# Finer-grained start of the K/V prologue: split first loads, half-slot high/low splits, and a reordered opening matmul sequence

A Trainium2 kernel in raw Bass, reviewed for correctness before it was run.

## The reference

~~~python
import jax, jax.numpy as jnp
from jax import lax
import numpy as np
D_MODEL = 2048
BATCH = 1
SEQ = 512
DEPTH = 1
BLOCK = 128
ROPE_THETA = 10000.0
LN_EPS = 1e-5
A_HEADS = 16
A_KV_HEADS = 2
A_GROUP = A_HEADS // A_KV_HEADS
A_HEAD_DIM = 64
A_WINDOW = 128
A_WIDTH = A_HEADS * A_HEAD_DIM
A_KV_WIDTH = A_KV_HEADS * A_HEAD_DIM
B_PATTERNS = ((128, 1), (512, 4), (2048, 16))
B_N_GROUPS = len(B_PATTERNS)
B_HEADS_PER_GROUP = 4
B_HEAD_DIM = 128
B_GROUP_WIDTH = B_HEADS_PER_GROUP * B_HEAD_DIM
B_QKV_WIDTH = B_N_GROUPS * B_GROUP_WIDTH
B_OUT_WIDTH = B_GROUP_WIDTH
N_BRANCHES = 2
IN_SIZES = (A_WIDTH, A_KV_WIDTH, A_KV_WIDTH, A_WIDTH,
            B_QKV_WIDTH, B_QKV_WIDTH, B_QKV_WIDTH, B_OUT_WIDTH,
            D_MODEL, D_MODEL)
D_IN = sum(IN_SIZES)
IN_OFFSETS = tuple(int(o) for o in np.cumsum(IN_SIZES)[:-1])
DN_ALPHA = float((2 * DEPTH) ** 0.25)
DN_BETA = float((8 * DEPTH) ** -0.25)
kernel_name = "hybrid_swa_sink_dilated_gated_deepnorm"
def apply_rope(t, positions):
    half = t.shape[-1] // 2
    inv_freq = ROPE_THETA ** (-jnp.arange(half, dtype=jnp.float32) / half)
    ang = positions.astype(jnp.float32)[..., None] * inv_freq
    cos = jnp.cos(ang)[:, :, None, :]
    sin = jnp.sin(ang)[:, :, None, :]
    t1 = t[..., :half].astype(jnp.float32)
    t2 = t[..., half:].astype(jnp.float32)
    out = jnp.concatenate([t1 * cos - t2 * sin, t2 * cos + t1 * sin], axis=-1)
    return out.astype(t.dtype)
def pad_seq(t):
    pad = (-t.shape[1]) % BLOCK
    return jnp.pad(t, [(0, 0), (0, pad)] + [(0, 0)] * (t.ndim - 2))
def banded_attention(q, k, v, max_dist, sink=None):
    n, L, kvh, g, dh = q.shape
    nb = L // BLOCK
    qb = q.reshape(n, nb, BLOCK, kvh, g, dh)
    kb = k.reshape(n, nb, BLOCK, kvh, dh)
    vb = v.reshape(n, nb, BLOCK, kvh, dh)
    zero_blk = ((0, 0), (1, 0), (0, 0), (0, 0), (0, 0))
    kk = jnp.concatenate([jnp.pad(kb, zero_blk)[:, :-1], kb], axis=2)
    vv = jnp.concatenate([jnp.pad(vb, zero_blk)[:, :-1], vb], axis=2)
    s = jnp.einsum('ncqhgd,nckhd->nchgqk', qb, kk,
                   preferred_element_type=jnp.float32) * (dh ** -0.5)
    q_idx = jnp.arange(BLOCK)[:, None] + BLOCK
    k_idx = jnp.arange(2 * BLOCK)[None, :]
    dist = q_idx - k_idx
    band = (dist >= 0) & (dist <= max_dist)
    key_pos = jnp.arange(nb)[:, None] * BLOCK - BLOCK + jnp.arange(2 * BLOCK)[None, :]
    mask = band[None] & (key_pos >= 0)[:, None, :]
    s = jnp.where(mask[None, :, None, None], s, -jnp.inf)
    m = jnp.max(s, axis=-1)
    if sink is not None:
        sk = sink.astype(jnp.float32)[None, None, :, :, None]
        m = jnp.maximum(m, sk)
    p = jnp.exp(s - m[..., None])
    denom = jnp.sum(p, axis=-1)
    if sink is not None:
        denom = denom + jnp.exp(sk - m)
    o = jnp.einsum('nchgqk,nckhd->ncqhgd', p, vv.astype(jnp.float32))
    denom_t = denom.transpose(0, 1, 4, 2, 3)
    o = o / denom_t[..., None]
    lse = (m.transpose(0, 1, 4, 2, 3) + jnp.log(denom_t)).reshape(n, L, kvh, g)
    return o.reshape(n, L, kvh, g, dh), lse
def dilated_group(q, k, v, window, dilation):
    bn, s_len, h, dh = q.shape
    L = s_len // dilation
    def to_sub(t):
        return t.reshape(bn, L, dilation, h, dh).transpose(0, 2, 1, 3, 4).reshape(bn * dilation, L, h, dh)
    qs, ks, vs = pad_seq(to_sub(q)), pad_seq(to_sub(k)), pad_seq(to_sub(v))
    o, lse = banded_attention(qs[:, :, :, None, :], ks, vs, window // dilation)
    o = o[:, :L, :, 0].reshape(bn, dilation, L, h, dh).transpose(0, 2, 1, 3, 4).reshape(bn, s_len, h, dh)
    lse = lse[:, :L, :, 0].reshape(bn, dilation, L, h).transpose(0, 2, 1, 3).reshape(bn, s_len, h)
    return o, lse
def layer_norm(z, g, b):
    z = z.astype(jnp.float32)
    mu = jnp.mean(z, axis=-1, keepdims=True)
    var = jnp.mean(jnp.square(z - mu), axis=-1, keepdims=True)
    return (z - mu) * lax.rsqrt(var + LN_EPS) * g.astype(jnp.float32) + b.astype(jnp.float32)
def hybrid_layer(x, positions, w_in, b_gate, sinks, w_pa, w_pb, w_out, ln_g, ln_b):
    bn, s_len, _ = x.shape
    h = jnp.einsum('bsd,de->bse', x, w_in)
    (qa, ka, va, gate_a, qb, kb, vb, gate_b, mg_a, mg_b) = jnp.split(h, IN_OFFSETS, axis=-1)
    qa = apply_rope(qa.reshape(bn, s_len, A_HEADS, A_HEAD_DIM), positions)
    ka = apply_rope(ka.reshape(bn, s_len, A_KV_HEADS, A_HEAD_DIM), positions)
    va = va.reshape(bn, s_len, A_KV_HEADS, A_HEAD_DIM)
    qa = qa.reshape(bn, s_len, A_KV_HEADS, A_GROUP, A_HEAD_DIM)
    o_a, _ = banded_attention(pad_seq(qa), pad_seq(ka), pad_seq(va), A_WINDOW - 1,
                              sink=sinks.reshape(A_KV_HEADS, A_GROUP))
    o_a = o_a[:, :s_len].reshape(bn, s_len, A_WIDTH)
    n_b = B_N_GROUPS * B_HEADS_PER_GROUP
    qb = apply_rope(qb.reshape(bn, s_len, n_b, B_HEAD_DIM), positions)
    kb = apply_rope(kb.reshape(bn, s_len, n_b, B_HEAD_DIM), positions)
    vb = vb.reshape(bn, s_len, n_b, B_HEAD_DIM)
    outs, lses = [], []
    for gi, (window, dilation) in enumerate(B_PATTERNS):
        sl = slice(gi * B_HEADS_PER_GROUP, (gi + 1) * B_HEADS_PER_GROUP)
        o_g, lse_g = dilated_group(qb[:, :, sl], kb[:, :, sl], vb[:, :, sl], window, dilation)
        outs.append(o_g)
        lses.append(lse_g)
    wts = jax.nn.softmax(jnp.stack(lses, axis=0), axis=0)
    o_b = jnp.sum(wts[..., None] * jnp.stack(outs, axis=0), axis=0).reshape(bn, s_len, B_OUT_WIDTH)
    y_a = jnp.einsum('bse,ed->bsd', (o_a * jax.nn.silu(gate_a.astype(jnp.float32))).astype(x.dtype), w_pa)
    y_b = jnp.einsum('bse,ed->bsd', (o_b * jax.nn.silu(gate_b.astype(jnp.float32))).astype(x.dtype), w_pb)
    merged = jax.nn.sigmoid(mg_a + b_gate[0]) * y_a + jax.nn.sigmoid(mg_b + b_gate[1]) * y_b
    sub = jnp.einsum('bsd,de->bse', merged, w_out)
    out = layer_norm(DN_ALPHA * x.astype(jnp.float32) + sub.astype(jnp.float32), ln_g, ln_b)
    return out.astype(x.dtype)
def setup_inputs(seed: int = 0) -> dict:
    key = jax.random.key(seed)
    ks = jax.random.split(key, 10)
    x = jax.random.normal(ks[0], (BATCH, SEQ, D_MODEL), jnp.float32)
    positions = jnp.broadcast_to(jnp.arange(SEQ, dtype=jnp.int32)[None, :], (BATCH, SEQ))
    col_scale = np.concatenate([
        np.full((n,), DN_BETA if i in (2, 6) else 1.0, np.float32) for i, n in enumerate(IN_SIZES)])
    w_in = (jax.random.normal(ks[1], (DEPTH, D_MODEL, D_IN), jnp.float32)
            * (D_MODEL ** -0.5) * jnp.asarray(col_scale))
    b_gate = 0.01 * jax.random.normal(ks[2], (DEPTH, N_BRANCHES, D_MODEL), jnp.float32)
    sinks = 0.5 * jax.random.normal(ks[3], (DEPTH, A_HEADS), jnp.float32)
    w_pa = jax.random.normal(ks[4], (DEPTH, A_WIDTH, D_MODEL), jnp.float32) * (A_WIDTH ** -0.5) * DN_BETA
    w_pb = jax.random.normal(ks[5], (DEPTH, B_OUT_WIDTH, D_MODEL), jnp.float32) * (B_OUT_WIDTH ** -0.5) * DN_BETA
    w_out = jax.random.normal(ks[6], (DEPTH, D_MODEL, D_MODEL), jnp.float32) * (D_MODEL ** -0.5) * DN_BETA
    ln_g = 1.0 + 0.02 * jax.random.normal(ks[7], (DEPTH, D_MODEL), jnp.float32)
    ln_b = 0.02 * jax.random.normal(ks[8], (DEPTH, D_MODEL), jnp.float32)
    return {"x": x, "positions": positions, "w_in": w_in, "b_gate": b_gate, "sinks": sinks,
            "w_pa": w_pa, "w_pb": w_pb, "w_out": w_out, "ln_g": ln_g, "ln_b": ln_b}
def reference(x, positions, w_in, b_gate, sinks, w_pa, w_pb, w_out, ln_g, ln_b):
    for layer in range(DEPTH):
        x = hybrid_layer(x, positions, w_in[layer], b_gate[layer], sinks[layer], w_pa[layer],
                         w_pb[layer], w_out[layer], ln_g[layer], ln_b[layer])
    return x
_drawn_inputs = setup_inputs
def setup_inputs(seed=0):
    import zlib
    import numpy as np
    out = dict(_drawn_inputs(seed))
    spreads = {}
    factors = {'w_in': 3.684,
     'b_gate': 27.455,
     'sinks': 37.309,
     'w_pa': 5.534,
     'w_pb': 6.467,
     'w_out': 4.201,
     'ln_g': 7.989,
     'ln_b': 8.087}
    for name, (base, spread) in spreads.items():
        noise = np.random.default_rng([zlib.crc32(name.encode()), seed]).standard_normal(out[name].shape)
        drawn = base * np.exp(spread * noise) if base else spread * noise
        out[name] = __import__('jax').numpy.asarray(drawn.astype(out[name].dtype))
    for name, factor in factors.items():
        out[name] = (out[name] * factor).astype(out[name].dtype)
    return out
~~~

## The kernel before

This version passed the check below.

Parts that the change does not touch are left out, as marked.

~~~python
from contextlib import ExitStack
import concourse.bass as bass
from concourse import mybir
F32 = mybir.dt.float32
F32R = mybir.dt.float32r
I32 = mybir.dt.int32
ALU = mybir.AluOpType
ACT = mybir.ActivationFunctionType
P = 128
SEQ = 512
D = 2048
NR = 4
KT = D // P
A_HEADS, A_KV, A_DH = 16, 2, 64
B_GROUPS, B_HEADS, B_DH = 3, 4, 128
A_WIDTH = A_HEADS * A_DH
KV_WIDTH = A_KV * A_DH
GW = B_HEADS * B_DH
QA = 0
KA = QA + A_WIDTH
GA = KA + 2 * KV_WIDTH
QB = GA + A_WIDTH
KB = QB + B_GROUPS * GW
VB = KB + B_GROUPS * GW
GB = VB + B_GROUPS * GW
MG = GB + GW
ALPHA = 2.0 ** 0.25
EPS = 1e-5
A_SCALE = A_DH ** -0.5
B_SCALE = B_DH ** -0.5
MASKED = -1.0e30
RING = 4
LOADS = 4
SLOT = 1024
PRO_JOBS = 12
A_ITERS, A_JOBS, A_UNITS = 4, 8, 8
B_JOBS, B_UNITS = 24, 4
M_ITERS, M_JOBS = 8, 12
O_UNITS, O_JOBS = 2, 56
HALF = KT // 2
QUAD = D // 2
WARM_UP = 40
AHEAD = 2
MIX_STEPS = 6
def parts_b(m):
    for d in range(2):
        unit = 2 * (m % 2) + d
        for n in range(2):
            if m < 2 or unit or n:
                yield 2 * d + n, unit, (2 * P if m < 2 else 0) + n * P
SUMS, SUMS_APART = 18, 3
def job_a(i): return i * A_JOBS + PRO_JOBS
def job_b(h): return h * B_JOBS + (PRO_JOBS + A_ITERS * A_JOBS)
def job_m(n): return n * M_JOBS + (PRO_JOBS + A_ITERS * A_JOBS + B_HEADS * B_JOBS)
JOB_O = PRO_JOBS + A_ITERS * A_JOBS + B_HEADS * B_JOBS + M_ITERS * M_JOBS
def fills_a(bank, i): return i
def fills_b(bank, h): return h * (3 if bank < 3 else 2) + fills_a(bank, A_ITERS)
# ... lines 58 to 62 left out
def unit_b(h): return h * B_UNITS + A_ITERS * A_UNITS
def stages(starts, usual, first=None):
    plan = {}
    for k, name in ((0, "normalise"), (2, "values"), (1, "turn_probs"), (3, "scores")):
# ... lines 67 to 70 left out
A_PLAN = stages([u * 3 for u in range(A_UNITS)], (2, 3, 5), (3, 5, 6))
# ... lines 72 to 82 left out
B_PLAN = head_stages(1, 2, 3, 10, 11, 12, 14, 16, 18, 20, 28)
B_PLAN_MERGE = head_stages(0, 1, 1, 5, 5, 6, 7, 7, 8, 9, 13)
# ... lines 85 to 93 left out
A_BLOCKS = list(groups([(8, (0, 1, 2, 3))]))
B_BLOCKS = list(groups([(8, (0, 1, 2)), (8, (3, 0, 1, 2), (0, 1, 2, 3)), (8, (0, 1, 2, 3))]))
ROPE_PLAN = {g + 1: (b[1], b[3]) for g, b in enumerate(B_BLOCKS) if b[5] and b[1] < 2 and b[3] < 3}
ROPE_PLAN_FIRST = {g + ((4, 3, 2)[b[3]] if b[1] == 0 else 1): (b[1], b[3])
                   for g, b in enumerate(B_BLOCKS) if b[5] and b[1] < 2 and b[3] < 3}
M_BLOCKS = list(groups([(4, (0, 1)), (4, (2, 3)), (2, (0, 1)), (2, (2, 3))], 1))
P1, P6, P7, P5, P4, P2, P3 = range(7)
FIRST_JOB = (0, 16)
QUARTER_JOB = (32, 36)
LAST_JOB = (40, 48)
BANKS = {P1: (0, 1), P6: (2, 3), P7: (4, 5), P5: (6, 7), P2: (0, 1), P3: (2, 3)}
POOL_LOW = (0, 1, 16, 17, 18, 32, 33, 34, 35, 44, 46, 50, 52, 53)
LN_ROWS = (2, 3, 0, 1)
END_HIGH = (17, 19, 21, 23, 25, 27)
TOGETHER = 6
LN_SPLIT = (D, 1024, 896, 1408)
LN_FIRST = 1024
# ... lines 111 to 135 left out
O_STEPS = list(o_steps())
def build(nc, xT, x, pos, w_in, gate_bias, sinks, w_pa, w_pb, w_out, ln_g, ln_b, rope_rows, mask_a_in, mask_b_in, out):
    with ExitStack() as ctx:
        base = (nc.sbuf_base + 63) // 64 * 64
        fence = ctx.enter_context(nc.sbuf_tensor("arena", [P, (nc.sbuf_usable_end - base - 64) // 4], F32))
# ... lines 141 to 151 left out
        def sem(name):
            return ctx.enter_context(nc.semaphore(name))
# ... lines 154 to 209 left out
        sink_scaled = sb("sink_scaled", [P, A_HEADS])
        negmax = sb("negmax", [P, 2, 2])
        denom, rdenom = sb("denom", [P, 2, 2]), sb("rdenom", [P, 2, 2])
        stats = sb("stats", [P, NR, 4, 6])
        variance, root, correction = sb("variance", [P, NR]), sb("root", [P, NR]), sb("correction", [P, NR])
        meanvar, rstd, shift = sb("meanvar", [P, NR, 2]), sb("rstd", [P, NR]), sb("shift", [P, NR])
        acc = [ctx.enter_context(nc.psum_tensor(f"acc{b}", [P, SEQ], F32)) for b in range(4)]
        ps_scores = ctx.enter_context(nc.psum_tensor("ps_scores", [P, 2 * SEQ], F32))
        ps_turn = ctx.enter_context(nc.psum_tensor("ps_turn", [P, SEQ], F32))
        ps_out = ctx.enter_context(nc.psum_tensor("ps_out", [P, SEQ], F32))
        banks = [acc[0][:], acc[1][:], acc[2][:], acc[3][:], ps_scores[:, 0:SEQ], ps_scores[:, SEQ:2 * SEQ], ps_turn[:], ps_out[:]]
        q_left = nc.dram_tensor("q_left", (O_UNITS, HALF, P, 4 * SEQ), F32).ap()
        q_four = nc.dram_tensor("q_four", (O_UNITS, HALF, P, SEQ), F32).ap()
        raw_in = [sem(f"raw_in{s}") for s in range(RING)]
        first_in = [sem(f"first_in{n}") for n in range(PRO_JOBS)]
        x_lo_done, kv_full, k_read = sem("x_lo_done"), sem("kv_full"), sem("k_read")
        hi_done, lo_done, slot_used = sem("hi_done"), sem("lo_done"), sem("slot_used")
        full, free = [sem(f"full{b}") for b in range(8)], [sem(f"free{b}") for b in range(8)]
        small_in, mask_b_in_sem, row_in, store = sem("small_in"), sem("mask_b_loaded"), sem("row_in"), sem("store")
        x_in = [sem(f"x_in{r}") for r in range(NR)]
        pos_in = sem("pos_in")
        ident_step, table_step, table_arg, table_done = sem("ident_step"), sem("table_step"), sem("table_arg"), sem("table_done")
        sink_step, sink_set = sem("sink_step"), sem("sink_set")
        swapped, rope_parts, rope_done = sem("swapped"), sem("rope_parts"), sem("rope_done")
        v_out, v_turned, v_hi_ready, v_a_ready = sem("v_out"), sem("v_turned"), sem("v_hi_ready"), sem("v_a_ready")
        k_split, q_hi_done, q_ready = sem("k_split"), sem("q_hi_done"), sem("q_ready")
        sig_ready, rows_copied = sem("sig_ready"), sem("rows_copied")
        scores_ready, scores_seen, negmax_ready = sem("scores_ready"), sem("scores_seen"), sem("negmax_ready")
        probs_ready, probsT_psum, probsT_ready = sem("probs_ready"), sem("probsT_psum"), sem("probsT_ready")
        probsT_rest, recip_ready, normalised = sem("probsT_rest"), sem("recip_ready"), sem("normalised")
        out_psum, out_gated = sem("out_psum"), sem("out_gated")
# ... lines 241 to 273 left out
        def low_ready(engine, q):
            if q < 0:
                engine.wait_ge(lo_done, JOB_O + q + (1 - PRO_JOBS + 4))
            elif q in POOL_LOW:
                engine.wait_ge(lo_done, JOB_O + (1 - PRO_JOBS + 4) + POOL_LOW.index(q))
            else:
                engine.wait_ge(lo_done_dve, sum(n not in POOL_LOW for n in range(q + 1)))
# ... lines 281 to 286 left out
        def _(sp):
            def job(n, first, off, pieces):
                slot = off % RING
                loads = reversed(list(pieces(raw[:, slot, :])))
                if not first:
                    sp.wait_ge(lo_done, n + (off - RING + 1 - PRO_JOBS + 4))
                for dst, src in loads:
                    sp.dma_start(dst, src).then_inc(raw_in[slot], 16)
            def wait_split(n):
                m, part = divmod(n, 3)
                if part == 0:
                    sp.wait_ge(lo_done, m + 1)
                else:
                    sp.wait_ge(x_lo_done, 2 * m + part)
            def halves(dst, src):
                return [(dst[h:h + P // 2], src[h:h + P // 2]) for h in (0, P // 2)]
# ... lines 303 to 329 left out
                                   w_in_v[:, 4 * q + k, MG + D * g:MG + D * (g + 1)][:, cols])
                        elif g == 2:
                            yield t[:, 256 * k:256 * k + 256], w_pa_v[:, 4 * q + k, cols]
                        elif k < 2:
                            yield from halves(t[:, 256 * k:256 * k + 256], w_pb_v[:, 2 * q + k, cols])
                return pieces
            def load_o(q):
                if q < QUARTER_JOB[0]:
                    n, (k, h) = q // 16, divmod(q % 16, 2)
                    return q_left[n, k, :, 2 * SEQ * h:2 * SEQ * h + 2 * SEQ]
                if q < LAST_JOB[0]:
                    n, m = divmod(q - QUARTER_JOB[0], 4)
                    return q_four[n, 2 * m:2 * m + 2].rearrange("e p c -> p e c")
                n, k = divmod(q - LAST_JOB[0], 8)
                return w_out_v[:, HALF + k, QUAD * n:QUAD * n + QUAD]
            for n in range(PRO_JOBS):
                m, part = divmod(n, 3)
                if part == 0:
                    sp.dma_start(first_raw[:, n, :].rearrange("p (k c) -> p k c", k=4), w_in_v[:, 4 * m:4 * m + 4, KA:GA])\
                        .then_inc(first_in[n], 16)
                else:
                    k = 4 * m + 2 * (part - 1)
                    sp.dma_start(first_raw[:, n, :].rearrange("p (k c) -> p k c", k=2), xT_v[:, k:k + 2, :])\
                        .then_inc(first_in[n], 16)
            sp.dma_start(rope_col[:], rope_rows).then_inc(pos_in, 16)
            sp.dma_start(pos_row[:], pos.partition_broadcast(P)).then_inc(pos_in, 16)
            for q in range(RING):
                job(None, True, q, load_a(0, q))
            sp.dma_start(mask_a[:], mask_a_in).then_inc(small_in, 16)
            sp.dma_start(sink_row[:], sinks.partition_broadcast(P)).then_inc(small_in, 16)
            sp.dma_start(gbias[:], gate_bias).then_inc(small_in, 16)
# ... lines 361 to 392 left out
            def load_row(piece):
                half, which = divmod(piece, 2)
                dst, src = ((g_row, ln_g), (b_row, ln_b))[which]
                c = slice(QUAD * half, QUAD * half + QUAD)
                sp.dma_start(dst[:, c], src[c].partition_broadcast(P)).then_inc((row_in, far_in)[half], 16)
            iter_a(0, RING)
            with sp.Fori(1, A_ITERS) as i:
# ... lines 400 to 418 left out
                sp.wait_ge(finished, 2 * (n - 1) + 2)
                sp.dma_start(out_v[r, :, LN_SPLIT[n]:D], z[:, r, LN_SPLIT[n]:D]).then_inc(store, 16)
            sp.wait_ge(store, 16 * (2 * NR + 1))
        @block.gpsimd
        def _(pool):
            nc.gpsimd.memset(ident[:], 0.0).then_inc(ident_step, 1)
            pool.wait_ge(ident_step, 1)
            nc.gpsimd.affine_select(out=ident[:], in_=ident[:], compare_op=ALU.not_equal, fill=1.0, base=0,
                                    pattern=[[-1, P]], channel_multiplier=1).then_inc(ident_step, 1)
            def low(dst, src, hi, n):
                pool.wait_ge(hi_done, n + 1)
                left, right = slice(0, SLOT // 2), slice(SLOT // 2, SLOT)
                nc.gpsimd.tensor_tensor(dst[:, left], src[:, left], hi[:, left].bitcast(F32), ALU.subtract)
                nc.gpsimd.tensor_tensor(dst[:, right], src[:, right], hi[:, right].bitcast(F32), ALU.subtract)\
                    .then_inc(lo_done, 1)
            for m in range(4):
                low(w_lo[:, m, :], first_raw[:, 3 * m, :], w_hi[:, m, :], 3 * m)
            sums = []
            for n in range(O_UNITS):
                c1, c2 = slice(QUAD * n, QUAD * n + SEQ), slice(QUAD * n + SEQ, QUAD * n + QUAD)
                b11, b12 = w_out_v[:, 0:HALF, c1], w_out_v[:, 0:HALF, c2]
                b21, b22 = w_out_v[:, HALF:KT, c1], w_out_v[:, HALF:KT, c2]
                left = q_left[n].rearrange("k p (q c) -> p k q c", q=4)
                copy, q2, q3, q1 = (left[:, :, q, :] for q in range(4))
                q4 = q_four[n].rearrange("k p c -> p k c")
                sums += [(copy, b11, False), (q1, b11, False), (q3, b22, False), (q1, b12, True), (q3, b12, True),
                         (q2, q1, False), (q2, b22, True), (q4, q2, False), (q4, b21, True)]
            apart = SUMS_APART
            for n, (dst, src, add) in enumerate(sums):
                with pool.Fori(n * apart, (n + 1) * apart) as i:
                    for s in range(RING):
                        low(w_lo[:, s, :], raw[:, s, :], w_hi[:, s, :], i * RING + (PRO_JOBS + s))
                if n:
                    pool.wait_ge(summed, 16 * n)
                if add:
                    nc.gpsimd.dma_start(dst, src, accum_op=ALU.add).then_inc(summed, 16)
                else:
                    nc.gpsimd.dma_start(dst, src).then_inc(summed, 16)
            with pool.Fori(SUMS * apart, (JOB_O - PRO_JOBS) // RING) as i:
                for s in range(RING):
                    low(w_lo[:, s, :], raw[:, s, :], w_hi[:, s, :], i * RING + (PRO_JOBS + s))
            for q in POOL_LOW:
                hi, lo = slot_o(q)
                low(lo, raw[:, q % RING, :], hi, JOB_O + q)
            pool.wait_ge(row_in, 32)
            pool.wait_ge(far_in, 32)
            for n, r in enumerate(LN_ROWS[1:]):
                columns, width = z[:, r, LN_SPLIT[n + 1]:D], slice(LN_SPLIT[n + 1], D)
                pool.wait_ge(centred, n + 1)
                nc.gpsimd.tensor_tensor(columns, columns, g_row[:, width], ALU.mult).then_inc(finished, 1)
                pool.wait_ge(finished, 2 * n + 1)
                nc.gpsimd.tensor_tensor(columns, columns, b_row[:, width], ALU.add).then_inc(finished, 1)
        @block.scalar
        def _(act):
            def high(n, off):
                s = off % RING
                act.wait_ge(raw_in[s], n * (16 * LOADS // RING) +
                            (16 * LOADS * (off // RING + 1) - 16 * LOADS * PRO_JOBS // RING))
                act.wait_ge(slot_used, n + (off - 2 * RING - RING + 1))
                nc.scalar.activation(w_hi[:, s, :], raw[:, s, :], ACT.Copy).then_inc(hi_done, 1)
            def exps_a(u, a):
                lo, buf = P if u % 4 == 0 else 0, u % 2
# ... lines 481 to 522 left out
            def probs_out(kind, u, a):
# ... lines 524 to 528 left out
                src = ps_turn[:, c * P:4 * P].rearrange("p (c q) -> p c q", q=P)
                nc.scalar.activation(dst, src, ACT.Copy).then_inc(probsT_ready, 1)
            def q_high(i):
                act.wait_ge(rope_done, ropes_a(i, 2))
                for hh in range(2):
                    rows = slice(A_DH * hh, A_DH * hh + A_DH)
                    nc.scalar.activation(q_split[rows, 2 + hh, :], q_a[rows, 1, :], ACT.Copy).then_inc(q_hi_done, 1)
            def attend(kind, plan, g, first_unit, i, between=None):
                if kind == "a" and g == 0:
                    q_high(i)
                for stage, u in plan.get(g, ()):
                    if stage == "scores":
                        if between:
                            between()
                        (exps_a if kind == "a" else exps_b)(u, first_unit + u)
                    if stage == "collect":
                        collect(u, i, first_unit)
                    if stage == "weigh":
                        weigh(i)
                    if stage == "spread":
                        spread(u, i)
                    if stage == "division":
                        divide_b(u, i)
                    if stage == "turn_probs":
                        probs_out(kind, u, first_unit + u)
            for n in range(PRO_JOBS):
                m, part = divmod(n, 3)
                act.wait_ge(first_in[n], 16)
                k = 4 * m + 2 * (part - 1)
                dst = w_hi[:, m, :] if part == 0 else x_hi[:, k:k + 2, :].rearrange("p k c -> p (k c)")
                nc.scalar.activation(dst, first_raw[:, n, :], ACT.Copy).then_inc(hi_done, 1)
            for off in range(AHEAD):
                high(job_a(0), off)
            def swap_halves(dst, src, half, done):
                if not (isinstance(done, int) and done == 0):
                    act.wait_ge(rope_done, done)
                for k in range(P // half):
                    last = nc.scalar.activation(dst[half * k:half * (k + 1), :],
                                                src[half * (k ^ 1):half * ((k ^ 1) + 1), :], ACT.Copy)
                last.then_inc(swapped, 1)
            low_half, high_half = slice(0, P // 2), slice(P // 2, P)
# ... lines 570 to 584 left out
            def iter_a(i, with_attention):
                for g, (job, _, _, bank, _, last, opens, _) in enumerate(A_BLOCKS):
# ... lines 587 to 590 left out
                    if not with_attention and g == 2:
                        act.wait_ge(kv_full, 2)
                        nc.scalar.activation(by_block(vT_a[:]), by_residue(ps_out[:]), ACT.Copy).then_inc(v_out, 1)
                        swap_halves(shifted[:], ps_scores[:, 0:SEQ], 32, 0)
                    if not with_attention and g == 13:
# ... lines 596 to 598 left out
                    if not with_attention and g == 10:
                        act.wait_ge(v_turned, 1)
                        nc.scalar.activation(twice(v_hi_a), turned_v(), ACT.Copy).then_inc(v_hi_ready, 1)
                    if last and bank < 2:
                        act.wait_ge(full[bank], fills_a(bank, i) + 1)
# ... lines 604 to 669 left out
            def high_o(q):
                s, (hi, _) = q % RING, slot_o(q)
                act.wait_ge(raw_in[s], 16 * JOB_O - 16 * LOADS * PRO_JOBS // RING + 16 * (q // RING + 1))
                if q < O_JOBS - (TOGETHER - RING):
                    act.wait_ge(slot_used, JOB_O + (q - 2 * RING - RING + 1))
                elif q == O_JOBS - (TOGETHER - RING):
                    act.wait_ge(full[7], fills_o(7) + 2)
                nc.scalar.activation(hi, raw[:, s, :], ACT.Copy).then_inc(hi_done, 1)
            def pair_high(n):
                ks = slice(2 * n, 2 * n + 2)
                act.wait_ge(full[3], fills_m(3, M_ITERS - 1) + 1)
                act.wait_ge(s_base, 2 * n + 2)
                nc.scalar.activation(s_hi[:, ks, 0:2, :], merged[:, ks, :].rearrange("p k (c t) -> p k c t", c=2), ACT.Copy)                    .then_inc(s_hi_ready, 1)
            def sums_high(n):
                ks = slice(2 * n, 2 * n + 2)
                act.wait_ge(s_sums, 2 * n + 2)
                nc.scalar.activation(s_hi[:, ks, 2:4, :], s_sum[:, ks, 2:4, :], ACT.Copy).then_inc(s_sums_high, 1)
            def copy_one(n):
                for t in range(2):
                    bank = bank_o(P1, n, t)
                    act.wait_ge(full[bank], fills_o(bank) + n + 1)
                    if n:
                        act.wait_ge(z_scaled, 6 * n)
                    nc.scalar.activation(sum_two[:, t, :], banks[bank], ACT.Copy).then_inc(copied_one, 1)
            def end_high(n):
                part, ks = divmod(n, 2)
                ks = slice(4 * ks, 4 * ks + 4)
                rows = slice(HALF + ks.start, HALF + ks.stop)
                if part == 2:
                    act.wait_ge(s_four, ks.stop // 4)
                    dst, src = merged_r[:, ks, 0:2 * P], merged[:, ks, 2 * P:SEQ]
                else:
                    act.wait_ge(full[3], fills_m(3, M_ITERS))
                    dst, src = end_hi[:, part, ks, :], merged[:, rows, 2 * P * part:2 * P * part + 2 * P]
                nc.scalar.activation(dst, src, ACT.Copy).then_inc(end_hi_ready, 1)
            def jobs_o():
                for q in range(O_JOBS):
# ... lines 707 to 723 left out
                    if q == 43:
                        nc.scalar.activation(ps_turn[:], b_row[:, 0:SEQ], ACT.Copy)
                        nc.scalar.activation(ps_out[:], b_row[:, SEQ:LN_FIRST], ACT.Copy).then_inc(rows_copied, 1)
                    if q == 50:
                        row_root(1)
# ... lines 729 to 749 left out
            for n in (2, 3):
                if n == NR - 1:
# ... lines 752 to 754 left out
                    nc.scalar.activation(acc[0][:, 0:LN_SPLIT[n] - LN_FIRST], g_row[:, more], ACT.Copy)
                    nc.scalar.activation(acc[2][:, 0:LN_SPLIT[n] - LN_FIRST], b_row[:, more], ACT.Copy).then_inc(rows_copied, 1)
                row_root(n)
                centre(n)
        @block.vector
        def _(dve):
# ... lines 761 to 767 left out
            c2 = 0.0019350051879882812
            c3 = two_pi - c1 - c2
            magic = 1.5 * 2.0 ** 23
            pi = 3.141592
            def reduce_angle(dst, src, unit, offset):
                chain(nc.vector.tensor_scalar(turns[:], src, 1.0 / (two_pi * unit), offset, ALU.mult, ALU.add))
                chain(nc.vector.tensor_scalar(turns[:], turns[:], magic, -magic, ALU.add, ALU.add))
                for k, c in enumerate((c1, c2, c3)):
                    chain(nc.vector.scalar_tensor_tensor(dst, turns[:], -c * unit, src if k == 0 else dst,
                                                         ALU.mult, ALU.add))
            def x_low(e):
                n = 3 * (e // 2) + 1 + e % 2
                dve.wait_ge(hi_done, n + 1)
                lo, hi = (t[:, 2 * e:2 * e + 2, :].rearrange("p k c -> p (k c)") for t in (x_lo, x_hi))
                nc.vector.tensor_tensor(lo, first_raw[:, n, :], hi.bitcast(F32), ALU.subtract).then_inc(x_lo_done, 1)
            for e in range(8):
                x_low(e)
            dve.wait_ge(pos_in, 32)
            chain(nc.vector.tensor_copy(angle[:], pos_row[:]))
            chain(nc.vector.tensor_scalar(angle[:], angle[:], rope_col[:, 0:1], None, ALU.mult))
            reduce_angle(angle[:], angle[:], 65536.0, 0.0)
            for rest, turn in ((rest_cos, 0.25), (rest_sin, 0.0)):
                reduce_angle(rest[:], angle[:], 1.0, turn)
                chain(nc.vector.tensor_scalar(rest[:], rest[:], two_pi * turn, -pi, ALU.add, ALU.max))
                nc.vector.tensor_scalar(rest[:], rest[:], pi, None, ALU.min).then_inc(table_arg, 1)
            dve.wait_ge(small_in, 48)
            nc.vector.tensor_scalar(sink_scaled[:], sink_row[:], 1.0 / A_SCALE, None, ALU.mult).then_inc(sink_step, 1)
            dve.wait_ge(sink_step, 1)
            dve.wait_ge(table_done, 2)
            def orders(branch):
                return (by_block, by_residue) if branch == "a" else (lambda t: t, lambda t: t)
# ... lines 799 to 833 left out
            def mix(i, first_unit):
# ... lines 835 to 838 left out
                nc.vector.tensor_tensor(gap[:], least[:].unsqueeze(1).to_broadcast([P, 2, B_UNITS]), both_stats[:, 0, :, :],
                                        ALU.subtract).then_inc(mixed, 1)
            def factor(i):
                dve.wait_ge(weighed, i + 1)
# ... lines 843 to 859 left out
            def probs_rest(kind, u, a):
# ... lines 861 to 864 left out
                nc.vector.tensor_tensor(probsT_lo[:, c:4, :], ps_turn[:, c * P:4 * P].rearrange("p (c q) -> p c q", q=P),
                                        probsT_hi[:, c:4, :].bitcast(F32), ALU.subtract).then_inc(probsT_rest, 1)
            def split_gated(kind, gated, tile, done):
                hi, lo = (t[:, bass.ds(tile, 1), :].rearrange("p t s -> p (t s)") for t in (og_hi, og_lo))
# ... lines 869 to 871 left out
                dve.wait_ge(og_hi_ready, done + 1)
                nc.vector.tensor_tensor(lo, gated, hi.bitcast(F32), ALU.subtract).then_inc(og_ready, 1)
            def gate_out(kind, u, a, i):
                dve.wait_ge(out_psum, a + 1)
# ... lines 876 to 883 left out
            def gate_head(i, first_unit):
                dve.wait_ge(out_psum, first_unit + B_UNITS)
                nc.vector.tensor_tensor(gate_b[:], ps_out[:], gate_b[:], ALU.mult).then_inc(out_gated, 1)
                dve.wait_ge(out_gated, i + (A_ITERS * A_UNITS + 1))
                split_gated("b", gate_b[:], i + 2 * A_ITERS, i + 2 * A_ITERS)
# ... lines 889 to 924 left out
            dve.wait_ge(v_hi_ready, 1)
            nc.vector.tensor_tensor(twice(v_lo_a), turned_v(), twice(v_hi_a).bitcast(F32), ALU.subtract).then_inc(v_a_ready, 1)
            rope(k_rot[:], shifted[:], ps_scores[:, 0:SEQ], kv_full, k_read, 1, 0, "a", cos_a, sin_a)
            dve.wait_ge(rope_done, 1)
            half = [slice(A_DH * hh, A_DH * hh + A_DH) for hh in range(2)]
            for kv in range(A_KV):
                for hh in range(2):
                    nc.vector.tensor_copy(k_hi_a[half[hh], kv, :], k_rot[half[kv], :]).then_inc(k_split, 1)
            dve.wait_ge(k_split, 4)
            for kv in range(A_KV):
                for hh in range(2):
                    nc.vector.tensor_tensor(k_lo_a[half[hh], kv, :], k_rot[half[kv], :],
                                            k_hi_a[half[kv], kv, :].bitcast(F32), ALU.subtract).then_inc(k_split, 1)
            def split_q(j, done):
                dve.wait_ge(rope_done, done + 2 + j)
                for hh in range(2):
                    nc.vector.tensor_copy(q_split[half[hh], hh, :], q_a[half[hh], 0, :]).then_inc(q_hi_done, 1)
                for hh in range(2):
                    q_low(j, hh, done)
            def q_low(j, hh, done):
                dve.wait_ge(q_hi_done, done * 2 + (2 * j + 1 + hh))
                nc.vector.tensor_tensor(q_split[half[1 - hh], 2 * j + hh, :], q_a[half[hh], j, :],
                                        q_split[half[hh], 2 * j + hh, :].bitcast(F32), ALU.subtract).then_inc(q_ready, 1)
            def iter_a(i, with_attention):
                for g, (job, _, _, bank, _, last, opens, _) in enumerate(A_BLOCKS):
# ... lines 950 to 1018 left out
            def left_base(n):
                ks, x11, x21, x22 = left_parts(n)
                dve.wait_ge(merged_ready, HALF + 2 * n + 2)
                nc.vector.tensor_tensor(x21, x21, x22, ALU.subtract).then_inc(s_base, 1)
                dve.wait_ge(s_base, 2 * n + 1)
                nc.vector.tensor_tensor(x21, x21, x11, ALU.subtract).then_inc(s_base, 1)
            def left_sums(n):
                ks, x11, s2, x22 = left_parts(n)
# ... lines 1027 to 1067 left out
            def left_products(n):
# ... lines 1069 to 1081 left out
                for t in range(2):
                    p7, p7_free = filled(P7, n, t)
                    dve.wait_ge(free[bank_o(P6, n, t)], fills_o(2 + t) + n + 1)
                    nc.vector.tensor_tensor(sum_three[:, t, :], sum_two[:, t, :], p7, ALU.subtract).then_inc(p7_free, 1)
                for t in range(2):
                    p5, p5_free = filled(P5, n, t)
                    scaled_add(t, 1, p5).then_inc(z_ready, 1)
                    scaled_add(2 + t, 1, p5).then_inc(p5_free, 1)
            def left_sides(n, t):
# ... lines 1091 to 1094 left out
                part = row_part(t, 1, n)
                nc.vector.tensor_tensor(part, part, sum_two[:, t, :], ALU.subtract).then_inc(z_scaled, 1)
                dve.wait_ge(free[bank_o(P5, n, t)], fills_o(6 + t) + n + 1)
                part = row_part(2 + t, 1, n)
                nc.vector.tensor_tensor(part, part, sum_three[:, t, :], ALU.subtract).then_inc(z_scaled, 1)
            def right_stats(n):
                for t in range(2):
# ... lines 1102 to 1112 left out
            def row_moments(n, r, seen):
                dve.wait_ge(stats_ready, seen)
                nc.vector.bn_aggr(meanvar[:, n, :], stats[:, r, :, :].rearrange("p n s -> p (n s)")).then_inc(ln_step, 1)
                dve.wait_ge(ln_step, 6 * n + 1)
                nc.vector.tensor_scalar(variance[:, n:n + 1], meanvar[:, n, 1:2], EPS, None, ALU.add).then_inc(var_ready, 1)
            def row_scale(n):
                var, inv, cor = variance[:, n:n + 1], rstd[:, n:n + 1], correction[:, n:n + 1]
# ... lines 1120 to 1125 left out
                dve.wait_ge(ln_step, 6 * n + 4)
                nc.vector.tensor_scalar(inv, inv, cor, None, ALU.mult).then_inc(ln_step, 1)
                dve.wait_ge(ln_step, 6 * n + 5)
                nc.vector.tensor_scalar(shift[:, n:n + 1], meanvar[:, n, 0:1], inv, -1.0,
                                        ALU.mult, ALU.mult).then_inc(ln_step, 1)
            def row_near(n, r):
# ... lines 1132 to 1137 left out
                nc.vector.scalar_tensor_tensor(whole, whole, mean, ps_scores[:, 0:width],
                                               ALU.subtract, ALU.mult).then_inc(scaled, 1)
                dve.wait_ge(scaled, 3 * n + 1)
                nc.vector.scalar_tensor_tensor(left, left, inv, ps_turn[:], ALU.mult, ALU.add).then_inc(scaled, 1)
                nc.vector.scalar_tensor_tensor(right, right, inv, ps_out[:, 0:width - SEQ],
                                               ALU.mult, ALU.add).then_inc(scaled, 1)
                if n == NR - 1:
                    dve.wait_ge(rows_copied, 2)
                    more, width = z[:, r, LN_FIRST:LN_SPLIT[n]], LN_SPLIT[n] - LN_FIRST
                    nc.vector.scalar_tensor_tensor(more, more, mean, acc[0][:, 0:width],
                                                   ALU.subtract, ALU.mult).then_inc(scaled, 1)
                    dve.wait_ge(scaled, 3 * NR + 1)
                    nc.vector.scalar_tensor_tensor(more, more, inv, acc[2][:, 0:width],
# ... lines 1151 to 1227 left out
        def _(pe):
            started = [False]
            def products(into, is_full, pairs, cols, start, stop, released):
                n = 3 * len(pairs)
                k = 0
                for s_hi, s_lo, m_hi, m_lo in pairs:
                    for s, m in ((s_hi, m_hi), (s_hi, m_lo), (s_lo, m_hi)):
                        ins = nc.tensor.matmul(into[:, 0:cols], s, m, start=start and k == 0, stop=stop and k == n - 1)
                        if k == 0 and released and started[0]:
                            ins.then_inc(slot_used, 1)
                        started[0] = True
                        k += 1
                if stop:
                    ins.then_inc(is_full, 1)
            def x_moving(k):
                return x_hi[:, k, :], x_lo[:, k, :]
            def scores_a(u):
# ... lines 1245 to 1312 left out
                            if u == 0:
                                for bank in range(4):
                                    pe.wait_ge(free[bank], fills_b(bank, i + 1))
                            for c, unit, at_col in parts_b(u):
                                grp, tile = (at_col // P - 1, unit) if u < 2 else (0, unit - 1 + at_col // P)
                                dst, moving = ps_out[:, unit * P:unit * P + P], probsT[:, c, :]
                                if u >= 2:
                                    dst, moving = by_residue(ps_out[:])[:, :, unit, :], moving.rearrange("p (r j) -> p r j", r=NR)
                                last = nc.tensor.matmul(dst, v_b[:, tile, grp * P:grp * P + P], moving,
                                                        start=u == 0 and c == 0, stop=u == B_UNITS - 1 and c == 3)
                        last.then_inc(out_psum, 1)
            pe.wait_ge(ident_step, 2)
            for _ in range(WARM_UP):
                nc.tensor.transpose(ps_turn[:, 0:P], ident[:], ident[:])
            tiles = (ps_scores[:, 0:SEQ], ps_out[:])
            first = [[slice(256 * k + P * t, 256 * k + P * t + P) for t in range(2)] for k in range(2)]
            pe.wait_ge(hi_done, 2)
            for k in range(2):
                for t in range(2):
                    nc.tensor.matmul(tiles[t], w_hi[:, 0, first[k][t]], x_hi[:, k, :], start=k == 0, stop=False)
            pe.wait_ge(lo_done, 1)
            for k in range(2):
                for t in range(2):
                    nc.tensor.matmul(tiles[t], w_lo[:, 0, first[k][t]], x_hi[:, k, :], start=False, stop=False)
            pe.wait_ge(x_lo_done, 1)
            for k in range(2):
                for t in range(2):
                    nc.tensor.matmul(tiles[t], w_hi[:, 0, first[k][t]], x_lo[:, k, :], start=False, stop=False)
            started[0] = True
            for e in range(1, 8):
                m = e // 2
                if e % 2 == 0:
                    pe.wait_ge(lo_done, m + 1)
                pe.wait_ge(x_lo_done, e + 1)
                for t, bank in enumerate((ps_scores[:, 0:SEQ], ps_out[:])):
                    pairs = []
                    for k in range(2):
                        c = slice(256 * (2 * (e % 2) + k) + P * t, 256 * (2 * (e % 2) + k) + P * t + P)
                        pairs.append((w_hi[:, m, c], w_lo[:, m, c], *x_moving(2 * e + k)))
                    products(bank, kv_full, pairs, SEQ, e == 0, e == 7, t == 0 and e % 2 == 0)
            def ready(n, off):
                pe.wait_ge(lo_done, n + (off + 1 - PRO_JOBS + 4))
            def iter_a(i, with_attention):
                for g, (job, _, q, bank, first, last, opens, released) in enumerate(A_BLOCKS):
                    if with_attention:
                        attend("a", A_PLAN, g, unit_a(i - 1), i - 1)
                    elif g == 8:
                        pe.wait_ge(v_out, 1)
                        pe.wait_ge(ident_step, 2)
                        for b in range(4):
                            t = nc.tensor.transpose(ps_turn[:, b * P:b * P + P], vT_a[:, b * P:b * P + P], ident[:])
                        t.then_inc(v_turned, 1)
                    if opens:
                        ready(job_a(i), job)
                    if first and with_attention:
# ... lines 1368 to 1452 left out
def kernel(x, positions, w_in, b_gate, sinks, w_pa, w_pb, w_out, ln_g, ln_b):
# ... lines 1454 to 1482 left out
    args = [nc.dram_tensor(n, a.shape, mybir.dt.from_np(a.dtype), kind="ExternalInput").ap() for n, a in arrays.items()]
    out = nc.dram_tensor("out", (1, SEQ, D), F32, kind="ExternalOutput").ap()
# ... lines 1485 to 1488 left out
~~~

## The change

The change shortens the time before the first real matmul. The first weight job and first x job are each loaded and split into high and low parts in two halves, with new semaphores `half_hi`, `half_lo` and `x_half_lo` announcing the first halves, so TensorE can start on K-tile 0 early. Each later pair of K-tiles then runs high·high, high·low and low·high rounds, each waiting only for the operand it needs. The warm-up transposes drop from 40 to 26 to match the earlier start.

~~~diff
--- before.py
+++ after.py
@@ -38,9 +38,9 @@
 M_ITERS, M_JOBS = 8, 12
 O_UNITS, O_JOBS = 2, 56
 HALF = KT // 2
 QUAD = D // 2
-WARM_UP = 40
+WARM_UP = 26
 AHEAD = 2
 MIX_STEPS = 6
 def parts_b(m):
     for d in range(2):
@@ -221,8 +221,9 @@
         q_left = nc.dram_tensor("q_left", (O_UNITS, HALF, P, 4 * SEQ), F32).ap()
         q_four = nc.dram_tensor("q_four", (O_UNITS, HALF, P, SEQ), F32).ap()
         raw_in = [sem(f"raw_in{s}") for s in range(RING)]
         first_in = [sem(f"first_in{n}") for n in range(PRO_JOBS)]
+        half_hi, half_lo, x_half_lo = sem("half_hi"), sem("half_lo"), sem("x_half_lo")
         x_lo_done, kv_full, k_read = sem("x_lo_done"), sem("kv_full"), sem("k_read")
         hi_done, lo_done, slot_used = sem("hi_done"), sem("lo_done"), sem("slot_used")
         full, free = [sem(f"full{b}") for b in range(8)], [sem(f"free{b}") for b in range(8)]
         small_in, mask_b_in_sem, row_in, store = sem("small_in"), sem("mask_b_loaded"), sem("row_in"), sem("store")
@@ -341,9 +342,13 @@
                     n, m = divmod(q - QUARTER_JOB[0], 4)
                     return q_four[n, 2 * m:2 * m + 2].rearrange("e p c -> p e c")
                 n, k = divmod(q - LAST_JOB[0], 8)
                 return w_out_v[:, HALF + k, QUAD * n:QUAD * n + QUAD]
-            for n in range(PRO_JOBS):
+            for k in range(2):
+                w_half, x_half = first_raw[:, 0, 512 * k:512 * k + 512], first_raw[:, 1, 512 * k:512 * k + 512]
+                sp.dma_start(w_half.rearrange("p (k c) -> p k c", k=2), w_in_v[:, 2 * k:2 * k + 2, KA:GA]).then_inc(first_in[0], 16)
+                sp.dma_start(x_half, xT_v[:, k, :]).then_inc(first_in[1], 16)
+            for n in range(2, PRO_JOBS):
                 m, part = divmod(n, 3)
                 if part == 0:
                     sp.dma_start(first_raw[:, n, :].rearrange("p (k c) -> p k c", k=4), w_in_v[:, 4 * m:4 * m + 4, KA:GA])\
                         .then_inc(first_in[n], 16)
@@ -430,9 +435,17 @@
                 left, right = slice(0, SLOT // 2), slice(SLOT // 2, SLOT)
                 nc.gpsimd.tensor_tensor(dst[:, left], src[:, left], hi[:, left].bitcast(F32), ALU.subtract)
                 nc.gpsimd.tensor_tensor(dst[:, right], src[:, right], hi[:, right].bitcast(F32), ALU.subtract)\
                     .then_inc(lo_done, 1)
-            for m in range(4):
+            for half in range(2):
+                c = slice(512 * half, 512 * half + 512)
+                if half:
+                    pool.wait_ge(hi_done, 1)
+                else:
+                    pool.wait_ge(half_hi, 1)
+                nc.gpsimd.tensor_tensor(w_lo[:, 0, c], first_raw[:, 0, c], w_hi[:, 0, c].bitcast(F32), ALU.subtract)\
+                    .then_inc(lo_done if half else half_lo, 1)
+            for m in range(1, 4):
                 low(w_lo[:, m, :], first_raw[:, 3 * m, :], w_hi[:, m, :], 3 * m)
             sums = []
             for n in range(O_UNITS):
                 c1, c2 = slice(QUAD * n, QUAD * n + SEQ), slice(QUAD * n + SEQ, QUAD * n + QUAD)
@@ -550,9 +563,15 @@
                     if stage == "division":
                         divide_b(u, i)
                     if stage == "turn_probs":
                         probs_out(kind, u, first_unit + u)
-            for n in range(PRO_JOBS):
+            for half in range(2):
+                c = slice(512 * half, 512 * half + 512)
+                act.wait_ge(first_in[0], 16 * half + 16)
+                nc.scalar.activation(w_hi[:, 0, c], first_raw[:, 0, c], ACT.Copy).then_inc(hi_done if half else half_hi, 1)
+                act.wait_ge(first_in[1], 16 * half + 16)
+                nc.scalar.activation(x_hi[:, half, :], first_raw[:, 1, c], ACT.Copy).then_inc(hi_done if half else half_hi, 1)
+            for n in range(2, PRO_JOBS):
                 m, part = divmod(n, 3)
                 act.wait_ge(first_in[n], 16)
                 k = 4 * m + 2 * (part - 1)
                 dst = w_hi[:, m, :] if part == 0 else x_hi[:, k:k + 2, :].rearrange("p k c -> p (k c)")
@@ -779,9 +798,15 @@
                 n = 3 * (e // 2) + 1 + e % 2
                 dve.wait_ge(hi_done, n + 1)
                 lo, hi = (t[:, 2 * e:2 * e + 2, :].rearrange("p k c -> p (k c)") for t in (x_lo, x_hi))
                 nc.vector.tensor_tensor(lo, first_raw[:, n, :], hi.bitcast(F32), ALU.subtract).then_inc(x_lo_done, 1)
-            for e in range(8):
+            dve.wait_ge(half_hi, 2)
+            nc.vector.tensor_tensor(x_lo[:, 0, :], first_raw[:, 1, 0:SEQ], x_hi[:, 0, :].bitcast(F32), ALU.subtract)\
+                .then_inc(x_half_lo, 1)
+            dve.wait_ge(hi_done, 2)
+            nc.vector.tensor_tensor(x_lo[:, 1, :], first_raw[:, 1, SEQ:SLOT], x_hi[:, 1, :].bitcast(F32), ALU.subtract)\
+                .then_inc(x_lo_done, 1)
+            for e in range(1, 8):
                 x_low(e)
             dve.wait_ge(pos_in, 32)
             chain(nc.vector.tensor_copy(angle[:], pos_row[:]))
             chain(nc.vector.tensor_scalar(angle[:], angle[:], rope_col[:, 0:1], None, ALU.mult))
@@ -1324,33 +1349,40 @@
             pe.wait_ge(ident_step, 2)
             for _ in range(WARM_UP):
                 nc.tensor.transpose(ps_turn[:, 0:P], ident[:], ident[:])
             tiles = (ps_scores[:, 0:SEQ], ps_out[:])
-            first = [[slice(256 * k + P * t, 256 * k + P * t + P) for t in range(2)] for k in range(2)]
+            def columns(e, k, t):
+                c = 256 * (2 * (e % 2) + k) + P * t
+                return slice(c, c + P)
+            def first_round(e, ks, w, x, opens=False, ends=False):
+                for k in ks:
+                    for t in range(2):
+                        ins = nc.tensor.matmul(tiles[t], w[:, e // 2, columns(e, k, t)], x[:, 2 * e + k, :],
+                                               start=bool(opens) and k == ks[0], stop=ends and k == ks[-1])
+                        if opens is None and k == 0 and t == 0:
+                            ins.then_inc(slot_used, 1)
+                        if ends and k == ks[-1]:
+                            ins.then_inc(kv_full, 1)
+            pe.wait_ge(half_hi, 2)
+            first_round(0, (0,), w_hi, x_hi, opens=True)
+            pe.wait_ge(half_lo, 1)
+            first_round(0, (0,), w_lo, x_hi)
+            pe.wait_ge(x_half_lo, 1)
+            first_round(0, (0,), w_hi, x_lo)
             pe.wait_ge(hi_done, 2)
-            for k in range(2):
-                for t in range(2):
-                    nc.tensor.matmul(tiles[t], w_hi[:, 0, first[k][t]], x_hi[:, k, :], start=k == 0, stop=False)
+            first_round(0, (1,), w_hi, x_hi)
+            pe.wait_ge(x_lo_done, 1)
+            first_round(0, (1,), w_hi, x_lo)
             pe.wait_ge(lo_done, 1)
-            for k in range(2):
-                for t in range(2):
-                    nc.tensor.matmul(tiles[t], w_lo[:, 0, first[k][t]], x_hi[:, k, :], start=False, stop=False)
-            pe.wait_ge(x_lo_done, 1)
-            for k in range(2):
-                for t in range(2):
-                    nc.tensor.matmul(tiles[t], w_hi[:, 0, first[k][t]], x_lo[:, k, :], start=False, stop=False)
+            first_round(0, (1,), w_lo, x_hi)
             started[0] = True
             for e in range(1, 8):
-                m = e // 2
-                if e % 2 == 0:
-                    pe.wait_ge(lo_done, m + 1)
+                pe.wait_ge(hi_done, 3 * (e // 2) + e % 2 + 2)
+                first_round(e, (0, 1), w_hi, x_hi, opens=None if e % 2 == 0 else False)
                 pe.wait_ge(x_lo_done, e + 1)
-                for t, bank in enumerate((ps_scores[:, 0:SEQ], ps_out[:])):
-                    pairs = []
-                    for k in range(2):
-                        c = slice(256 * (2 * (e % 2) + k) + P * t, 256 * (2 * (e % 2) + k) + P * t + P)
-                        pairs.append((w_hi[:, m, c], w_lo[:, m, c], *x_moving(2 * e + k)))
-                    products(bank, kv_full, pairs, SEQ, e == 0, e == 7, t == 0 and e % 2 == 0)
+                first_round(e, (0, 1), w_hi, x_lo)
+                pe.wait_ge(lo_done, e // 2 + 1)
+                first_round(e, (0, 1), w_lo, x_hi, ends=e == 7)
             def ready(n, off):
                 pe.wait_ge(lo_done, n + (off + 1 - PRO_JOBS + 4))
             def iter_a(i, with_attention):
                 for g, (job, _, q, bank, first, last, opens, released) in enumerate(A_BLOCKS):
~~~

## The check

The check is the build for the chip, then a run in the instruction-level simulator with its race detector on. The run must end, and the outputs must be finite and agree with the reference within bounds. The ways it can end:

A. it passes
B. a data race: two accesses to the same memory (SBUF, PSUM or DRAM) that nothing orders, a PSUM bank conflict among them
C. a semaphore race: a wait that different increments can meet, or an increment or clear that is not ordered with a wait and can change what the wait sees
D. deadlock or hang: instructions wait on each other for ever, whether the build finds the cycle, the simulator stops, or the run times out
E. NaN or inf turns up in an output or on the way
F. wrong values: finite, but they differ from the reference by more than the check allows
G. a read of memory that was never written or still holds another tile's data, or an access out of bounds
H. the build refuses the kernel: no space, an operand or instruction that the hardware rules do not allow, or a check of the builder such as low-precision accumulation
I. the chip stops the program with an error

## The review, before the run

**DMA completion (highest risk).** Each of `first_in[0]` and `first_in[1]` used to count one DMA. SP now issues w0, x0, w1, x1 back to back with no wait between them. Both weight halves do `.then_inc(first_in[0], 16)` and both x halves do `.then_inc(first_in[1], 16)`.

ScalarE waits `act.wait_ge(first_in[0], 16 * half + 16)`. The wait for 32 is sound because it needs both loads. The wait for 16 is not. Its value can come from w0, from w1, or from a mixture of engine completions such as 9 of w0 and 7 of w1.

Issue order on SP does not close this. The Trainium skill's page "DMA: Bandwidth & Descriptors" says that a DMA runs on up to 16 engines that finish independently, that completion is not FIFO per issuing engine, and that two in-flight DMAs need separate semaphores. So nothing proves `first_raw[:, 0, 0:512]` has landed when the first Copy reads it. `first_in[1]` has the same fault for `first_raw[:, 1, 0:512]`.

The rest of the visible kernel avoids this pattern:
- `pos_in` is waited at its full 32 and `small_in` at its full 48.
- The row halves use separate `row_in` and `far_in`.
- `raw_in[s]` is waited for all loads of a job, and reuse of the slot is gated by `lo_done` or `lo_done_dve`.
- The accumulating DMAs wait on `summed` between issues.

A race detector should object to the first 16-wait even if simulated timing delivers w0 first.

**ScalarE counts.** Half 0 raises `half_hi` to 2 and half 1 raises `hi_done` to 2. Jobs 2..11 bring `hi_done` to 12, as before. Safe.

**Pool.** Half 0 waits `half_hi` ≥ 1, which is the weight copy. Half 1 waits `hi_done` ≥ 1. The prologue total of `lo_done` stays 4. Signalling only the later half on `lo_done` follows the practice already in `low`. Safe.

**VectorE.** It waits `half_hi` ≥ 2 and then `hi_done` ≥ 2. `x_lo_done` reaches 1 after the second half and 8 in all, so the thresholds in `wait_split` keep their meaning. Safe.

**PE, e = 0.** K-tiles 0 and 1 use weight columns 0..511, which are exactly the first half.
- K-tile 0 waits `half_hi` 2, `half_lo` 1 and `x_half_lo` 1.
- K-tile 1 waits `hi_done` 2, `x_lo_done` 1 and `lo_done` 1.

Every operand is covered.

**PE, e = 1..7.** `3 * (e // 2) + e % 2 + 2` gives 3, 5, 6, 8, 9, 11, 12. Each is one past the index of the x job, and the weight job comes earlier. `x_lo_done` ≥ e+1 and `lo_done` ≥ e//2+1 cover the low parts. Safe.

**slot_used.** `opens=None` increments at e = 2, 4, 6 on k = 0, t = 0. That is three increments, the same as `products` gave. All reads of the old slot precede it in PE order, so `high(job_a(0), 0)` with threshold 1 is still correct.

**kv_full and PSUM.** `start` is set once per bank at e = 0, k = 0. `stop` and the increment come at e = 7, k = 1, for t = 0 and then t = 1. `kv_full` 1 still means `ps_scores` is finished and 2 means `ps_out` too. The banks are distinct, and the warm-up uses only `ps_turn`.

**Shapes.** KA:GA is 256 wide, so two K-tiles fill 512 columns, and `xT_v[:, k, :]` is 512 wide. The halves tile the slot with no gap. Three extra semaphores look affordable, although some allocations are not shown.

**Numerics and progress.** The same three products are summed in another order. No wait cycle appears.

**Least trusted:** the wait for 16 on `first_in[0]`, and its twin on `first_in[1]`.

Chances: A 18%, B 6%, C 70%, D 1%, E 1%, F 1%, G 1%, H 2%, I 0%.

Forecast: C.

## The result

The version failed with a semaphore race.

~~~text
SemaphoreRace: Activation (I-2144) waits for semaphore $104 first_in0 >= 16, which can be met by SP (I-131) (incremented it to 16) and also by SP (I-133) (incremented it to 32): on hardware the wait may pass after either.
~~~

## The repair

A later version passed the same check. Against the failing version:

~~~diff
--- before.py
+++ after.py
@@ -217,18 +217,19 @@
         ps_scores = ctx.enter_context(nc.psum_tensor("ps_scores", [P, 2 * SEQ], F32))
         ps_turn = ctx.enter_context(nc.psum_tensor("ps_turn", [P, SEQ], F32))
         ps_out = ctx.enter_context(nc.psum_tensor("ps_out", [P, SEQ], F32))
         banks = [acc[0][:], acc[1][:], acc[2][:], acc[3][:], ps_scores[:, 0:SEQ], ps_scores[:, SEQ:2 * SEQ], ps_turn[:], ps_out[:]]
         q_left = nc.dram_tensor("q_left", (O_UNITS, HALF, P, 4 * SEQ), F32).ap()
         q_four = nc.dram_tensor("q_four", (O_UNITS, HALF, P, SEQ), F32).ap()
         raw_in = [sem(f"raw_in{s}") for s in range(RING)]
         first_in = [sem(f"first_in{n}") for n in range(PRO_JOBS)]
         half_hi, half_lo, x_half_lo = sem("half_hi"), sem("half_lo"), sem("x_half_lo")
+        halves_in = [sem(f"halves_in{n}") for n in range(4)]
         x_lo_done, kv_full, k_read = sem("x_lo_done"), sem("kv_full"), sem("k_read")
         hi_done, lo_done, slot_used = sem("hi_done"), sem("lo_done"), sem("slot_used")
         full, free = [sem(f"full{b}") for b in range(8)], [sem(f"free{b}") for b in range(8)]
         small_in, mask_b_in_sem, row_in, store = sem("small_in"), sem("mask_b_loaded"), sem("row_in"), sem("store")
         x_in = [sem(f"x_in{r}") for r in range(NR)]
         pos_in = sem("pos_in")
         ident_step, table_step, table_arg, table_done = sem("ident_step"), sem("table_step"), sem("table_arg"), sem("table_done")
         sink_step, sink_set = sem("sink_step"), sem("sink_set")
         swapped, rope_parts, rope_done = sem("swapped"), sem("rope_parts"), sem("rope_done")
@@ -339,20 +340,20 @@
                     n, (k, h) = q // 16, divmod(q % 16, 2)
                     return q_left[n, k, :, 2 * SEQ * h:2 * SEQ * h + 2 * SEQ]
                 if q < LAST_JOB[0]:
                     n, m = divmod(q - QUARTER_JOB[0], 4)
                     return q_four[n, 2 * m:2 * m + 2].rearrange("e p c -> p e c")
                 n, k = divmod(q - LAST_JOB[0], 8)
                 return w_out_v[:, HALF + k, QUAD * n:QUAD * n + QUAD]
             for k in range(2):
                 w_half, x_half = first_raw[:, 0, 512 * k:512 * k + 512], first_raw[:, 1, 512 * k:512 * k + 512]
-                sp.dma_start(w_half.rearrange("p (k c) -> p k c", k=2), w_in_v[:, 2 * k:2 * k + 2, KA:GA]).then_inc(first_in[0], 16)
-                sp.dma_start(x_half, xT_v[:, k, :]).then_inc(first_in[1], 16)
+                sp.dma_start(w_half.rearrange("p (k c) -> p k c", k=2), w_in_v[:, 2 * k:2 * k + 2, KA:GA]).then_inc(halves_in[2 * k], 16)
+                sp.dma_start(x_half, xT_v[:, k, :]).then_inc(halves_in[2 * k + 1], 16)
             for n in range(2, PRO_JOBS):
                 m, part = divmod(n, 3)
                 if part == 0:
                     sp.dma_start(first_raw[:, n, :].rearrange("p (k c) -> p k c", k=4), w_in_v[:, 4 * m:4 * m + 4, KA:GA])\
                         .then_inc(first_in[n], 16)
                 else:
                     k = 4 * m + 2 * (part - 1)
                     sp.dma_start(first_raw[:, n, :].rearrange("p (k c) -> p k c", k=2), xT_v[:, k:k + 2, :])\
                         .then_inc(first_in[n], 16)
@@ -560,21 +561,21 @@
                         weigh(i)
                     if stage == "spread":
                         spread(u, i)
                     if stage == "division":
                         divide_b(u, i)
                     if stage == "turn_probs":
                         probs_out(kind, u, first_unit + u)
             for half in range(2):
                 c = slice(512 * half, 512 * half + 512)
-                act.wait_ge(first_in[0], 16 * half + 16)
+                act.wait_ge(halves_in[2 * half], 16)
                 nc.scalar.activation(w_hi[:, 0, c], first_raw[:, 0, c], ACT.Copy).then_inc(hi_done if half else half_hi, 1)
-                act.wait_ge(first_in[1], 16 * half + 16)
+                act.wait_ge(halves_in[2 * half + 1], 16)
                 nc.scalar.activation(x_hi[:, half, :], first_raw[:, 1, c], ACT.Copy).then_inc(hi_done if half else half_hi, 1)
             for n in range(2, PRO_JOBS):
                 m, part = divmod(n, 3)
                 act.wait_ge(first_in[n], 16)
                 k = 4 * m + 2 * (part - 1)
                 dst = w_hi[:, m, :] if part == 0 else x_hi[:, k:k + 2, :].rearrange("p k c -> p (k c)")
                 nc.scalar.activation(dst, first_raw[:, n, :], ACT.Copy).then_inc(hi_done, 1)
             for off in range(AHEAD):
                 high(job_a(0), off)
~~~

## Which parts matter

Each of these was run through the same check:

- only the part of the repair at lines 226 to 226 (from `x_lo_done, kv_full, k_read = sem("x_lo_done"), sem("kv_full"), sem("k_`) of the failing version: failed with a semaphore race, as before
- the repair without its part at lines 348 to 349 (from `sp.dma_start(w_half.rearrange("p (k c) -> p k c", k=2), w_in_v[:, 2 * `) of the failing version: deadlocked ("DeadlockException: Deadlock detected! / simulate(): machine quiescent with 72 timeline(s) still parked — deadlock: /   core 0 I-1487: parked on SemWait { wait: SyncWait { sync_type: semaphore, id: 116, ant_name: Some("half_hi"), wait_mode: sem_ge_imm, wait_value: Some(1), wait_reg: None }, receive_overhead_ns: 35 }")
- the repair without its part at lines 569 to 571 (from `act.wait_ge(first_in[0], 16 * half + 16)`) of the failing version: deadlocked ("DeadlockException: Deadlock detected! / simulate(): machine quiescent with 72 timeline(s) still parked — deadlock: /   core 0 I-1487: parked on SemWait { wait: SyncWait { sync_type: semaphore, id: 116, ant_name: Some("half_hi"), wait_mode: sem_ge_imm, wait_value: Some(1), wait_reg: None }, receive_overhead_ns: 35 }")

## Why

**The fault.** The old loop gave each prologue job one DMA and one semaphore, so `act.wait_ge(first_in[n], 16)` could be met only by that DMA. The change puts two DMAs on one semaphore. In SP's `for k in range(2)` loop both weight halves end in `.then_inc(first_in[0], 16)`, and both x halves end in `.then_inc(first_in[1], 16)`. SP issues weight half 0, x half 0, weight half 1 and x half 1 with no wait between them.

ScalarE then runs `act.wait_ge(first_in[0], 16 * half + 16)`. At `half` = 0 this asks for 16, and at `half` = 1 it asks for 32.

**How the message arises.** In the code shown, `first_in[0]` has exactly two increments. SP (I-131), with the lower id, is the `k` = 0 load, and the message has it reach 16. SP (I-133) is the `k` = 1 load, and the message has it reach 32. The wait for 16 is the `half` = 0 trip.

Nothing delays the second load until that wait has passed, and nothing makes all of the first load's engine completions land before any of the second's. Increments of either load can therefore go into ">= 16". The tool says so: "on hardware the wait may pass after either."

The wait for 32 needs both loads, so it is not ambiguous. The data at risk is `first_raw[:, 0, 0:512]`, which the Copy into `w_hi[:, 0, c]` reads straight after the 16-wait.

`first_in[1]` has the same shape, with the x half read into `x_hi[:, 0, :]`. The message names only `first_in0`, and no run isolates the twin.

**The repair.** Three parts belong together:

- `halves_in = [sem(f"halves_in{n}") for n in range(4)]` creates one semaphore per load.
- SP increments `halves_in[2 * k]` and `halves_in[2 * k + 1]`.
- ScalarE waits `act.wait_ge(halves_in[2 * half], 16)` and `act.wait_ge(halves_in[2 * half + 1], 16)`.

Each count of 16 now has one possible source, which is the load that fills the bytes the Copy reads. This is a cure, because the wait now proves that its own data landed.

The part runs bear this out. The declaration alone still fails with the semaphore race, since neither the loads nor the waits use it.

Without the SP part, ScalarE waits on `halves_in[0]`, which no load increments. It never reaches the Copy that raises `half_hi`. Pool, whose first subtraction comes after `pool.wait_ge(half_hi, 1)`, stays parked, and that is the wait shown in the deadlock text.

Without the ScalarE part, the loads increment `halves_in` while ScalarE waits on `first_in[0]`, which now stays at 0. Pool is parked in the same place. The producer and consumer edits have to go in as a pair.

**What has nothing to do with it.** The repair leaves `half_hi`, `half_lo`, `x_half_lo`, the Pool and VectorE halves, `first_round` and `WARM_UP = 26` as they were, and the repaired version passed. `half_hi` also carries two increments and is waited at 1, and the check accepts it. Its two increments come from ScalarE Copies in order on one engine, unlike two loads in flight.

**Not settled.** The message counts I-131 before I-133 and says what hardware may do; it is not shown that ScalarE read stale data in the simulated run. It is also not shown whether separating only the weight halves would leave a second report on `first_in1` (not run).

## On a chip

It could do harm on a chip, though nothing shown was run on one. The Trainium skill's page "DMA: Bandwidth & Descriptors" says that the engines of a DMA finish independently and that a second DMA in flight on the same semaphore can fill the count early, with stale reads seen on trn2 in one test program. Here ScalarE could copy part of the first weight or x half into `w_hi` or `x_hi` before it landed.

## The review in hindsight

The review was right on letter and cause. The deciding step was to ask which increments could supply each threshold: "The wait for 32 is sound because it needs both loads. The wait for 16 is not." It then refused issue order on SP as proof of completion order, and placed the fault at the `first_in[0]` wait that the tool named.

It also set the new lines against the kernel's own habits (`pos_in` waited at 32, `small_in` at 48, `summed` waited between issues), which showed that a partial wait on a DMA semaphore shared by loads in flight was new among the lines shown. Its clearance of the PE, Pool and VectorE counts is borne out, because the repair left those lines alone and passed. Its claim about the twin on `first_in[1]` follows from the code, but the tool text confirms only `first_in0`.

## What to carry to other kernels

When one load is split in two to start work sooner and both pieces are in flight together, give each piece its own semaphore if any wait asks for less than the total. A partial count on a semaphore shared by two loads in flight does not say which load landed, while a wait for the full sum says that both did, provided nothing else raises that semaphore. Change the increments and the waits together, since either one alone deadlocked here. Two in-order increments from one compute engine, as on `half_hi`, are a different case and passed the check.
